# A change to a kernel

A Trainium2 kernel in Tile for eight cores. Each change is traced through the code before it is run; then its result is given, and at the end why.

## The inputs

From the reference program:

~~~python
D_MODEL = 2048
BATCH = 1
SEQ = 256
DEPTH = 2
POOL_WIDTH = D_MODEL // 2
POOL_WINDOWS = (2, 4, 8, 16)
POOL_GROUP = POOL_WIDTH // len(POOL_WINDOWS)
HEAD_DIM = 128
N_HEADS = (D_MODEL - POOL_WIDTH) // HEAD_DIM
N_KV = 2
GROUP_SIZE = N_HEADS // N_KV
ATT_WIDTH = N_HEADS * HEAD_DIM
KV_WIDTH = N_KV * HEAD_DIM
CMP_LEN = 32
CMP_STRIDE = 16
SLC_LEN = 64
SLC_TOPK = 16
WIN = 512
Q_BLOCK = 128
SLC_Q_CHUNK = 32
D_FF = -(-8 * D_MODEL // (3 * 256)) * 256
IN_COLS = POOL_WIDTH + ATT_WIDTH + 6 * KV_WIDTH + 3 * N_HEADS
NORM_EPS = 1e-6
NEG_INF = -1e30
FORCE_BONUS = 1e3
kernel_name = "hymba_pool_nsa_alibi_adaln_block"
_drawn_inputs = setup_float32
def setup_float32(seed: int = 0) -> dict:
    key = jax.random.key(0)
    ks = jax.random.split(key, 17)
    f32 = jnp.float32
    nrm = lambda k, shape, s: jax.random.normal(k, shape, f32) * s
    L = DEPTH
    return {
        "x": nrm(ks[0], (BATCH, SEQ, D_MODEL), 1.0),
        "c": nrm(ks[1], (BATCH, D_MODEL), 1.0),
        "w_ada": nrm(ks[2], (L, D_MODEL, 6 * D_MODEL), 0.5 * D_MODEL ** -0.5),
        "b_ada": nrm(ks[3], (L, 6 * D_MODEL), 0.02),
        "norm_g": 1.0 + nrm(ks[4], (L, 2, D_MODEL), 0.05),
        "w_in": nrm(ks[5], (L, D_MODEL, IN_COLS), D_MODEL ** -0.5),
        "q_gain": 1.0 + nrm(ks[6], (L, HEAD_DIM), 0.05),
        "k_gain": 1.0 + nrm(ks[7], (L, 3, HEAD_DIM), 0.05),
        "pe_cmp": nrm(ks[8], (L, 2, CMP_LEN, HEAD_DIM), 0.5),
        "w_cmp1": nrm(ks[9], (L, 2, CMP_LEN * HEAD_DIM, HEAD_DIM), (CMP_LEN * HEAD_DIM) ** -0.5),
        "w_cmp2": nrm(ks[10], (L, 2, HEAD_DIM, HEAD_DIM), HEAD_DIM ** -0.5),
        "w_pool": nrm(ks[11], (L, len(POOL_WINDOWS), POOL_GROUP, POOL_GROUP), POOL_GROUP ** -0.5),
        "pool_scale": 1.0 + nrm(ks[12], (L, POOL_WIDTH), 0.05),
        "w_out": nrm(ks[13], (L, D_MODEL, D_MODEL), D_MODEL ** -0.5),
        "w_gate_up": nrm(ks[14], (L, D_MODEL, 2 * D_FF), D_MODEL ** -0.5),
        "w_down": nrm(ks[15], (L, D_FF, D_MODEL), D_FF ** -0.5),
    }
def setup_float32(seed=0):
    import zlib
    import numpy as np
    out = dict(_drawn_inputs(seed))
    spreads = {}
    factors = {'q_gain': 8.0, 'k_gain': 8.0, 'pool_scale': 4.175}
    for name, (base, spread) in spreads.items():
        noise = np.random.default_rng([zlib.crc32(name.encode()), seed]).standard_normal(out[name].shape)
        drawn = base * np.exp(spread * noise) if base else spread * noise
        out[name] = __import__('jax').numpy.asarray(drawn.astype(out[name].dtype))
    for name, factor in factors.items():
        out[name] = (out[name] * factor).astype(out[name].dtype)
    return out
def setup_inputs():
    return {k: jnp.asarray(v).astype(jnp.bfloat16) for k, v in setup_float32(0).items()}
~~~

## The kernel

This version passes the check below.

~~~python
import numpy as np
import ml_dtypes
import concourse.bass as bass
from concourse import mybir
ALL = ("core_a", "core_b", "hbm")
AF = mybir.ActivationFunctionType
OP = mybir.AluOpType
AX = mybir.AxisListType
BF = mybir.dt.bfloat16
F32 = mybir.dt.float32
GROUPS = [list(range(8))]
T, D, L = 256, 2048, 2
FF = 704
EPS = 1e-6
NEG = -1e30
BLOCKS = [[0], [1]]
WINDOW_BYTES = 850_000
ORDER = """
O:r0A0,r0B0,kvA0,kvB0,rcA0,rcB0,r1A0,r1B0,yrA0,yrB0 00 01 mA- mB- i0 kA0 kB0 kA0 p0 qA0 kA0 qA0 kB0 kB0 kA0 qA0 qB0
kB0 uA0 qB0 uA0 aA0 qB0 uB0 aA0 aB0 aA0 uA0 uB0 aA0 aB0 uA0 uB0 02 aA0 aB0 uB0 03 aA0 aB0 04 aB0 aB0 oA0 oB0 nA0 nB0
gA0 gA0 gA0 gA0 gA0 gA0 gB0 gA0 gB0 gA0 gB0 gA0 gB0 gA0 gB0 gA0 gB0 gA0 gB0 gB0 dA0 gB0 gB0 dA0 gB0 dA0 gB0 dA0 dA0 05
dB0 dB0 dB0 sA0 dB0 dB0 LD O:r0A1,r0B1,kvA1,kvB1,rcA1,rcB1,r1A1,r1B1,yrA1 10 11 i1 p1 mA0 sB0 12 mB0 13 kA1 qA1 kB1
kA1 kA1 qA1 kB1 kB1 kA1 qA1 qB1 kB1 uA1 qB1 uA1 aA1 qB1 uB1 aA1 aB1 aA1 uA1 uB1 aA1 aB1 uA1 uB1 14 aA1 aB1 uB1 aA1 aB1
15 aB1 aB1 oA1 nA1 oB1 gA1 nB1 gA1 gA1 gA1 gA1 gB1 gA1 gB1 gA1 gB1 gA1 gB1 gA1 gB1 gA1 gB1 gA1 gB1 gA1 gB1 gB1 dA1 gB1
dA1 gB1 gB1 dA1 dA1 dB1 dA1 O:yrB1,frA1,frB1 dB1 dB1 dB1 sA1 dB1 fA1 sB1 fB1
"""
def input_shard_spec():
    return {
        "x": (None, None, ALL),
        "norm_g": (None, None, ALL),
        "w_out": (None, None, ALL),
        "w_down": (None, ALL, None),
        "w_pool": (None, ("core_a", "core_b"), None, "hbm"),
        "pool_scale": (None, ALL),
        "w_cmp1": (None, "core_b", None, None),
        "pe_cmp": (None, "core_b", None, None),
    }
def _tables():
    t = np.arange(T)
    alibi = np.zeros((8, 128, 2, 272), np.float32)
    end = np.arange(15) * 16 + 31
    for h in range(8):
        s = 2.0 ** -(h + 1)
        b = np.where(t[:, None] >= t[None, :], -s * (t[:, None] - t[None, :]), NEG)
        e = np.where(t[:, None] >= end[None, :], -s * (t[:, None] - end[None, :]), NEG)
        full = np.concatenate([b, e, np.zeros((T, 1))], 1)
        alibi[h] = full.reshape(2, 128, 272).transpose(1, 0, 2)
    pool = np.zeros((4, 128, 3, 128), np.float32)
    for gi, w in enumerate((2, 4, 8, 16)):
        lo = np.maximum(t + 1 - w, 0)
        cnt = (t + 1 - lo).astype(np.float32)
        a = ((t[:, None] >= lo[None, :]) & (t[:, None] <= t[None, :])) / cnt[None, :]
        a = a - np.eye(T)
        pool[gi, :, 0] = a[:128, :128]
        pool[gi, :, 1] = a[:128, 128:]
        pool[gi, :, 2] = a[128:, 128:]
    cols = np.zeros((8, 128, 16), np.float32)
    for c in range(8):
        r = c % 4
        isk = r in (0, 2)
        cols[c, :, 0] = -0.5 if isk else 0.0
        cols[c, :, 1] = 1.0 if r == 0 else 0.0
        cols[c, :, 2] = 1.0 if r == 2 else 0.0
        cols[c, :, 3] = 0.0 if isk else 1.0
        cols[c, :, 4] = (np.arange(128) >= 31).astype(np.float32)
        cols[c, :, 5] = 1.0
        cols[c, :, 6] = -0.5
        cols[c, :, 7] = -0.5
        for i in range(3):
            cols[c, 64 + 3 * c + i, 8 + i] = 1.0
    return alibi.astype(ml_dtypes.bfloat16), pool.astype(ml_dtypes.bfloat16), cols
def kernel(tc, ins, outs):
    nc = tc.nc
    out = outs[0]
    alibi_np, pool_np, cols_np = _tables()
    alibi_d = nc.inline_tensor(alibi_np, name="alibi_tab")
    pool_d = nc.inline_tensor(pool_np, name="pool_tab")
    cols_d = nc.inline_tensor(cols_np, name="cols_tab")
    ident_d = nc.inline_tensor(np.eye(128, dtype=np.float32), name="ident_tab")
    identb_d = nc.inline_tensor(np.eye(128, dtype=ml_dtypes.bfloat16), name="identb_tab")
    SYNC = mybir.DependencyInfo(mybir.DependencyClass.Sync, mybir.DependencyReason.DATA)
    stream = []
    def wdma(out_ap, in_ap, cost=1.0):
        d = nc.sync.dma_start(out=out_ap, in_=in_ap)
        n = 2 * cost
        for e in out_ap.shape:
            n *= e
        after = 0
        for prev, pn in reversed(stream):
            if after + n > WINDOW_BYTES:
                tc.add_manual_dep(d.ins, prev.ins.name, SYNC, reason="weight stream window")
                break
            after += pn
        stream.append((d, n))
        return d
    pid = nc.sync.partition_id()
    rr = pid % 4
    gg = pid // 4
    vpid = nc.vector.partition_id()
    cst = tc.sbuf_pool(name="cst", bufs=1)
    wp = tc.sbuf_pool(name="wp", bufs=1)
    ap_ = tc.sbuf_pool(name="act", bufs=1)
    ps_acc = tc.psum_pool(name="ps_acc", bufs=4)
    ps_sm = tc.psum_pool(name="ps_sm", bufs=4)
    with cst as cst, wp as wp, ap_ as act, ps_acc as ps_acc, ps_sm as ps_sm:
        def acc(shape, dt=F32):
            return ps_acc.tile(shape, dt, name="acc", tag="acc")
        def small(shape, dt=F32):
            return ps_sm.tile(shape, dt, name="smps", tag="smps")
        vr = cst.tile([58, 128], BF, name="vr")
        cols = cst.tile([128, 16], F32, name="cols")
        xa = cst.tile([128, 2, 256], BF, name="xa")
        identb = cst.tile([128, 128], BF, name="identb")
        ident = cst.tile([128, 128], F32, name="ident")
        nc.scalar.dma_start(out=vr[0:16, :], in_=ins["c"].rearrange("o (k p) -> (o k) p", p=128))
        nc.scalar.dma_start(out=identb[:], in_=identb_d[:, :])
        nc.scalar.dma_start(out=xa[:], in_=ins["x"][0].rearrange("(t p) f -> p t f", p=128))
        nc.scalar.dma_start(out=ident[:], in_=ident_d[:, :])
        nc.scalar.dma_start(out=vr[40:48, :], in_=ins["norm_g"].rearrange("l i (f p) -> (l i f) p", p=128))
        nc.scalar.dma_start(out=vr[48:50, :], in_=ins["q_gain"][:, :])
        nc.scalar.dma_start(out=vr[50:56, :], in_=ins["k_gain"].rearrange("l i p -> (l i) p"))
        nc.scalar.dma_start(out=vr[56:58, :], in_=ins["pool_scale"][:, :])
        def pid_loads():
            for l in range(L):
                nc.sync.dma_start(
                    out=vr[16 + 12 * l : 28 + 12 * l, :],
                    in_=ins["b_ada"][l : l + 1, :].rearrange("o (j c e) -> (o j) c e", j=6, c=8)[:, bass.ds(pid, 1), :].rearrange(
                        "j c (f p) -> j (c f) p", p=128
                    ),
                )
            nc.sync.dma_start(out=cols[:], in_=cols_d[bass.ds(pid, 1)].rearrange("o p n -> p (o n)"))
        ones = cst.tile([128, 1], BF, name="ones")
        nc.vector.memset(ones[:], 1.0)
        W = [dict() for _ in range(L)]
        def load_ada(l, j):
            t = wp.tile([128, 16, 256], BF, name=f"ada{j}", tag=f"ada{j % 3}")
            src = ins["w_ada"][l, :, bass.ds(pid * 256 + j * 2048, 256)].rearrange("(k p) n -> p k n", p=128)
            for k0, k1 in ((0, 6), (6, 11), (11, 16)):
                wdma(t[:, k0:k1], src[:, k0:k1])
            W[l]["ada", j] = t
        def col(l, o, n):
            return ins["w_in"][l][:, bass.ds(o, n)].rearrange("(k p) n -> p k n", p=128)
        def load_kv(l):
            hg = wp.tile([128, 16, 88], BF, name="w_hg")
            wdma(hg[:, :, 0:64], col(l, (rr // 2) * 256 + gg * 128 + (rr % 2) * 64 + 2048, 64), 2.0)
            wdma(hg[:, :, 64:88], ins["w_in"][l][:, 3584:3608].rearrange("(k p) n -> p k n", p=128), 2.0)
            mn = wp.tile([128, 16, 128], BF, name="w_mn")
            for h in (0, 8):
                wdma(mn[:, h : h + 8], col(l, rr * 256 + gg * 128 + 2560, 128)[:, h : h + 8], 2.0)
            c1 = wp.tile([64, 32, 128], BF, name="w_c1")
            c1s = ins["w_cmp1"][l, 0].rearrange("(l h d) n -> h d l n", l=32, h=2)[bass.ds(rr % 2, 1)].rearrange("h d l n -> d (h l) n")
            if l == 0:
                wdma(pe_raw[0:32, :], pe_src(0))
                wdma(pe_raw[32:64, :], pe_src(1))
            for h in (0, 16):
                wdma(c1[:, h : h + 16], c1s[:, h : h + 16], 2.0)
            W[l].update(hg=hg, mn=mn, c1=c1)
        def load_qu(l):
            wq = wp.tile([128, 16, 128], BF, name="w_q")
            for h in (0, 8):
                wdma(wq[:, h : h + 8], col(l, pid * 128 + 1024, 128)[:, h : h + 8], 2.0)
            c2 = wp.tile([128, 2, 128], BF, name="w_c2")
            wdma(c2[:], ins["w_cmp2"][l].rearrange("i p n -> p i n"))
            if l == 0:
                wdma(alibi[:], alibi_d[bass.ds(pid, 1)].rearrange("o p t n -> p (o t) n"))
                wdma(ptab[:], pool_d[bass.ds(pid // 2, 1)].rearrange("o p t n -> p (o t) n"))
            wu = wp.tile([128, 16, 256], BF, name="w_u")
            wdma(wu[:, 0:8], col(l, (pid // 2) * 256, 256)[:, 0:8])
            wdma(wu[:, 8:16], col(l, (pid // 2) * 256, 256)[:, 8:16])
            wpl = wp.tile([128, 2, 128], BF, name="w_pl")
            wdma(wpl[:], ins["w_pool"][l, 0].rearrange("(k p) n -> p k n", p=128))
            W[l].update(q=wq, u=wu, c2=c2, pl=wpl)
        def load_out(l):
            wo = wp.tile([128, 16, 256], BF, name="w_o")
            src = ins["w_out"][l].rearrange("(k p) n -> p k n", p=128)
            wdma(wo[:, 0:8], src[:, 0:8])
            wdma(wo[:, 8:16], src[:, 8:16])
            W[l]["o"] = wo
        def load_gu(l):
            ts = {}
            for c0, cn, cw in ((0, 256, 256), (256, 448, 512)):
                for h in range(2):
                    t = wp.tile([128, 8, 2, cw], BF, name=f"w_gu{c0}_{h}")
                    for k in range(0, 8, 2):
                        kk = h * 8 + k
                        s = ins["w_gate_up"][l, kk * 128 : (kk + 2) * 128, :].rearrange("(k p) (s c n) -> p k s c n", p=128, s=2, c=8)
                        for q in range(2):
                            wdma(t[:, k : k + 2, q, 0:cn], s[:, :, q, bass.ds(pid, 1), c0 : c0 + cn].rearrange("p k c n -> p k (c n)"))
                    ts[c0, h] = t
            W[l]["gu"] = ts
        def load_down(l):
            ts = []
            last = wp.tile([128, 2048], BF, name="w_dl")
            (nc.gpsimd if l == 0 else nc.vector).memset(last[64:128, :], 0.0)
            wdma(last[0:64, :], ins["w_down"][l, 640:704, :])
            for q in range(4):
                t = wp.tile([128, 5, 512], BF, name=f"w_d{q}")
                src = ins["w_down"][l, 0:640, q * 512 : q * 512 + 512].rearrange("(k p) n -> p k n", p=128)
                wdma(t[:, 0:3], src[:, 0:3])
                wdma(t[:, 3:5], src[:, 3:5])
                ts.append(t)
            W[l]["d"] = (ts, last)
        AT = []
        for b, blk in enumerate(BLOCKS):
            AT.append(cst.tile([128, 6, 128 * len(blk)], BF, name=f"A{b}"))
            nc.gpsimd.memset(AT[b][64:128, 5, :], 0.0)
        for l in range(L):
            load_ada(l, 0)
            if l == 0:
                pid_loads()
            load_ada(l, 1)
            if l == 0:
                pe_raw = cst.tile([64, 64], BF, name="pe_raw")
                def pe_src(i):
                    return ins["pe_cmp"][i, 0].rearrange("l (h d) -> l h d", h=2)[:, bass.ds(rr % 2, 1), :].rearrange("l h d -> l (h d)")
                alibi = cst.tile([128, 2, 272], BF, name="alibi")
                ptab = cst.tile([128, 3, 128], BF, name="ptab")
            load_kv(l)
            load_qu(l)
            load_ada(l, 2)
            load_out(l)
            load_ada(l, 3)
            load_ada(l, 4)
            load_gu(l)
            if l == 0:
                load_down(l)
            load_ada(l, 5)
        vps = small([128, 58], BF)
        nc.tensor.transpose(vps[:], vr[:], identb[0:58, 0:58])
        vc = cst.tile([128, 58], F32, name="vc")
        nc.vector.tensor_copy(vc[:], vps[:])
        th = cst.tile([128, 16], F32, name="cth")
        nc.scalar.activation(th[:], vc[:, 0:16], AF.Tanh, scale=0.5)
        cs = cst.tile([128, 16], F32, name="cs")
        nc.vector.scalar_tensor_tensor(out=cs[:], in0=th[:], scalar=1.0, in1=vc[:, 0:16], op0=OP.add, op1=OP.mult)
        cond = cst.tile([128, 16], BF, name="cond")
        nc.vector.tensor_scalar(out=cond[:], in0=cs[:], scalar1=0.5, scalar2=None, op0=OP.mult)
        qg = cst.tile([128, 2], F32, name="qg")
        nc.vector.tensor_scalar(out=qg[:], in0=vc[:, 48:50], scalar1=128.0**-0.5, scalar2=None, op0=OP.mult)
        mg = cst.tile([128, 2], F32, name="mg")
        for l in range(L):
            k = 50 + 3 * l
            nc.vector.tensor_scalar(out=mg[:, l : l + 1], in0=vc[:, k + 1 : k + 2], scalar1=cols[:, 1:2], scalar2=cols[:, 3:4], op0=OP.mult, op1=OP.add)
            nc.vector.scalar_tensor_tensor(
                out=mg[:, l : l + 1], in0=vc[:, k + 2 : k + 3], scalar=cols[:, 2:3], in1=mg[:, l : l + 1], op0=OP.mult, op1=OP.add
            )
        peT = cst.tile([64, 64], BF, name="peT")
        xps = small([128, 2, 256], BF)
        for tt in range(2):
            for ft in range(2):
                nc.tensor.transpose(xps[:, ft, tt * 128 : tt * 128 + 128], xa[:, tt, ft * 128 : ft * 128 + 128], identb[:])
        X = []
        for b, blk in enumerate(BLOCKS):
            n = 128 * len(blk)
            xt = act.tile([128, 2, n], F32, name=f"x{b}_0")
            nc.vector.tensor_copy(xt[:], xps[:, :, blk[0] * 128 : blk[0] * 128 + n])
            X.append(xt)
        MOD = [dict() for _ in range(L)]
        def ada(l, j):
            w = W[l]["ada", j]
            p = small([128, 2])
            for ft in range(2):
                for k in range(16):
                    nc.tensor.matmul(p[:, ft : ft + 1], lhsT=w[:, k, ft * 128 : ft * 128 + 128], rhs=cond[:, k : k + 1], start=k == 0, stop=k == 15)
            m = cst.tile([128, 2], F32, name=f"mod{l}_{j}")
            c0 = 16 + 12 * l + 2 * j
            nc.vector.tensor_tensor(out=m[:], in0=p[:], in1=vc[:, c0 : c0 + 2], op=OP.add)
            if j in (1, 4):
                g0 = 40 + 4 * l + (0 if j == 1 else 2)
                nc.vector.scalar_tensor_tensor(out=m[:], in0=m[:], scalar=1.0, in1=vc[:, g0 : g0 + 2], op0=OP.add, op1=OP.mult)
            if j == 5:
                nc.vector.tensor_scalar(out=m[:], in0=m[:], scalar1=0.5, scalar2=None, op0=OP.mult)
            MOD[l][j] = m
        SHAPE = dict(
            r0=("rcv0", lambda n: 2 * (n + 1) + n // 64),
            r1=("rcv1", lambda n: 2 * (n + 1) + n // 64),
            kv=("rkv", lambda n: n + 32),
            rc=("b8", lambda n: 2 * n),
            yr=("yr", lambda n: 2 * n),
            fr=("rcv0", lambda n: 2 * n),
        )
        BLK = {}
        def open_block(*keys):
            close_block()
            dst = []
            for nm, b in keys:
                tag, w = SHAPE[nm]
                dst.append(act.tile([128, 8, w(128 * len(BLOCKS[b]))], BF, name=f"{nm}_{b}", tag=f"{tag}_{b}"))
            ctx = tc.collective(replica_groups=GROUPS, shared_outs=[d[:] for d in dst], sems=len(keys))
            cc = ctx.__enter__()
            BLK["ctx"], BLK["cc"] = ctx, cc
            for k, d, sem in zip(keys, dst, cc.sems):
                BLK[k] = (d, sem)
        def close_block():
            ctx = BLK.pop("ctx", None)
            if ctx is not None:
                ctx.__exit__(None, None, None)
        def gather(key, src):
            dst, sem = BLK.pop(key)
            cc = BLK["cc"]
            inc = cc.remote_dma_broadcast_einops(
                dst[:].bitcast(mybir.dt.uint16), src.bitcast(mybir.dt.uint16), remote_sem=sem, repeat="R p f -> S p R f")
            cc.wait_inc(sem, inc, acquire=[dst[:]])
            return dst
        def alltoall(key, src):
            dst, sem = BLK.pop(key)
            cc = BLK["cc"]
            inc = cc.remote_dma_broadcast_einops(dst[:], src, remote_sem=sem, rearrange="R p S f -> S p R f")
            cc.wait_inc(sem, inc, acquire=[dst[:]])
            return dst
        def rsq(p, m, scale, expo, nm):
            n = p.shape[0]
            t = act.tile([n, m], F32, name=f"{nm}_ms")
            nc.vector.tensor_scalar(out=t[:], in0=p, scalar1=scale, scalar2=EPS, op0=OP.mult, op1=OP.add)
            o = act.tile([n, m], F32, name=f"{nm}_rs")
            nc.gpsimd.tensor_tensor(out=o[:], in0=t[:], in1=expo, op=OP.pow)
            return o
        def bcast(r, blk_n, nm, psum=None):
            p = small([128, 128 * blk_n])
            for i in range(blk_n):
                nc.tensor.matmul(p[:, i * 128 : i * 128 + 128], lhsT=r[:, i : i + 1].to_broadcast([128, 128]), rhs=ident[:], start=True, stop=True)
            return p
        def norm_send(l, b, which):
            nb = len(BLOCKS[b])
            n = 128 * nb
            xt = X[b]
            w = 2 * (n + 1)
            wt = w + 2 * nb
            snd = act.tile([128, wt], BF, name=f"snd{b}")
            sv = snd[:, 0:w].rearrange("p (f n) -> p f n", f=2)
            gp, sh = MOD[l][1 if which == 0 else 4], MOD[l][0 if which == 0 else 3]
            sq = act.tile([128, 2, n], BF, name=f"xsq{b}")
            nc.scalar.activation(sq[:], xt[:], AF.Square)
            p = small([128, nb])
            for i in range(nb):
                for ft in range(2):
                    nc.tensor.matmul(p[:, i : i + 1], lhsT=sq[:, ft, i * 128 : i * 128 + 128], rhs=ones[:], start=ft == 0, stop=ft == 1)
            for ft in range(2):
                nc.vector.tensor_scalar(out=sv[:, ft, 0:n], in0=xt[:, ft, :], scalar1=gp[:, ft : ft + 1], scalar2=None, op0=OP.mult)
            nc.vector.tensor_copy(sv[:, :, n : n + 1], sh[:].rearrange("p (f o) -> p f o", o=1))
            nc.vector.tensor_copy(snd[:, w:wt].bitcast(F32), p[:])
            R[b] = gather((f"r{which}", b), snd[:])
        def rstd(b, which):
            nb = len(BLOCKS[b])
            n = 128 * nb
            rcv = R[b]
            w = 2 * (n + 1)
            ss = act.tile([128, nb], F32, name=f"ss{b}")
            nc.vector.tensor_reduce(out=ss[:], in_=rcv[:, :, w : w + 2 * nb].bitcast(F32).rearrange("p r t -> p t r"), axis=AX.X, op=OP.add)
            r = rsq(ss[:], nb, 1.0 / D, cols[:, 6 : 6 + nb], f"x{b}")
            yield
            bp = bcast(r, nb, "x")
            bc = act.tile([128, n], F32, name=f"rbc{which}_{b}", tag=f"rbc_{b}")
            nc.scalar.copy(bc[:], bp[:])
            BC[b] = bc
        def ktile(rcv, k, n):
            r, ft = k // 2, k % 2
            return rcv[:, r, ft * (n + 1) : ft * (n + 1) + n + 1]
        def proj_mm(b, lhs, m):
            n = 128 * len(BLOCKS[b])
            p = acc([128, n + 1])
            for k in range(16):
                nc.tensor.matmul(p[0:m, :], lhsT=lhs(k), rhs=ktile(R[b], k, n), start=k == 0, stop=k == 15)
            return p
        def proj_ev(b, p, m, nm):
            n = 128 * len(BLOCKS[b])
            bias = act.tile([128, 1], F32, name=f"{nm}_b{b}")
            nc.vector.tensor_copy(bias[0:m], p[0:m, n : n + 1])
            t = act.tile([128, n], F32, name=f"{nm}_t{b}", tag={"u0": f"hg_t{b}", "u1": f"mn_t{b}", "q": f"gs{b}_0"}.get(nm, f"{nm}_t{b}"))
            nc.vector.tensor_tensor(out=t[0:m], in0=p[0:m, 0:n], in1=BC[b][0:m, :], op=OP.mult)
            return t, bias
        def headnorm(t, bias, b, gain, expo, dst, nm):
            nb = len(BLOCKS[b])
            n = 128 * nb
            sq = act.tile([128, n], BF, name=f"{nm}_sq{b}")
            nc.scalar.activation(sq[:], t[:], AF.Square, bias=bias[:])
            yield
            p = small([128, nb])
            for i in range(nb):
                nc.tensor.matmul(p[:, i : i + 1], lhsT=sq[:, i * 128 : i * 128 + 128], rhs=ones[:], start=True, stop=True)
            r = rsq(p[:], nb, 1.0 / 128, expo, f"{nm}{b}")
            m = t
            nc.vector.tensor_scalar(out=m[:], in0=t[:], scalar1=bias[:], scalar2=None, op0=OP.add)
            yield
            bp = bcast(r, nb, nm)
            nc.vector.scalar_tensor_tensor(out=dst, in0=m[:], scalar=gain, in1=bp[:], op0=OP.mult, op1=OP.mult)
        def pe_bias(l):
            if l == 0:
                peps = small([64, 64], BF)
                nc.tensor.transpose(peps[:], pe_raw[:], identb[0:64, 0:64])
                nc.vector.tensor_copy(peT[:], peps[:])
            p = small([128, 1])
            for i in range(32):
                nc.tensor.matmul(p[:], lhsT=W[l]["c1"][:, i, :], rhs=peT[:, 32 * l + i : 32 * l + i + 1], start=i == 0, stop=i == 31)
            t = act.tile([128, 1], F32, name="hidpe")
            nc.vector.tensor_copy(t[:], p[:])
            KV[l]["hidpe"] = t
        KV = [dict() for _ in range(L)]
        R, BC = {}, {}
        def dims(b):
            n = 128 * len(BLOCKS[b])
            if len(BLOCKS) == 1:
                return n, 0, 15
            return (n, 0, 7) if b == 0 else (n, 7, 15)
        def kv_stage(l, b):
            n, jl, jh = dims(b)
            nb = n // 128
            t0 = BLOCKS[b][0] * 128
            nj = jh - jl
            kvw = n + 32
            kch = KV[l]["kch"]
            snd = act.tile([128, kvw], BF, name=f"kvs{b}")
            if 2 * nj < 32:
                nc.gpsimd.memset(snd[:, n + 2 * nj : kvw], 0.0)
            rs = rstd(b, 0)
            next(rs)
            ph = proj_mm(b, lambda k: W[l]["hg"][:, k, :], 88)
            pm = proj_mm(b, lambda k: W[l]["mn"][:, k, :], 128)
            for _ in rs:
                pass
            tm, bm = proj_ev(b, pm, 128, "mn")
            hn = headnorm(tm, bm, b, mg[:, l : l + 1], expo2[:, 0:nb], snd[:, 0:n], "mn")
            next(hn)
            t, bias = proj_ev(b, ph, 88, "hg")
            nc.scalar.activation(kch[:, t0 : t0 + n], t[0:64, :], AF.Identity, bias=bias[0:64])
            yield
            next(hn)
            yield
            hp = small([128, nj])
            for i in range(32):
                nc.tensor.matmul(
                    hp[:], lhsT=W[l]["c1"][:, i, :], rhs=kch[:, i + 16 * jl : i + 16 * (jh - 1) + 1 : 16], start=i == 0, stop=i == 31
                )
            nc.vector.tensor_scalar(
                out=snd[:, n : n + 2 * nj].bitcast(F32), in0=hp[:], scalar1=KV[l]["hidpe"][:], scalar2=0.5, op0=OP.add, op1=OP.mult
            )
            gr = act.tile([128, n], F32, name=f"gr{b}")
            nc.vector.tensor_scalar(out=gr[64:88, :], in0=t[64:88, :], scalar1=bias[64:88], scalar2=None, op0=OP.add)
            yield
            for _ in hn:
                pass
            KV[l]["rk", b] = gather(("kv", b), snd[:])
            gp = small([128, nb, 3])
            for i in range(nb):
                nc.tensor.matmul(gp[:, i, :], lhsT=gr[64:88, i * 128 : i * 128 + 128], rhs=cols[64:88, 8:11], start=True, stop=True)
            gt = act.tile([128, nb, 3], F32, name=f"gt{b}")
            nc.scalar.activation(gt[:], gp[:], AF.Tanh, scale=0.5)
            gates = act.tile([128, nb, 3], F32, name=f"gates{b}")
            nc.vector.tensor_scalar(out=gates[:], in0=gt[:], scalar1=1.0, scalar2=0.5, op0=OP.add, op1=OP.mult)
            if BLOCKS[b][0] == 0:
                nc.vector.tensor_scalar(out=gates[:, 0, 0:1], in0=gates[:, 0, 0:1], scalar1=cols[:, 4:5], scalar2=None, op0=OP.mult)
            KV[l]["gates", b] = gates
        def q_stage(l, b):
            nb = len(BLOCKS[b])
            n = 128 * nb
            s2 = act.tile([128, 2 * n], BF, name=f"s2_{b}")
            KV[l]["s2", b] = s2
            pq = proj_mm(b, lambda k: W[l]["q"][:, k, :], 128)
            tq, bq = proj_ev(b, pq, 128, "q")
            qT = act.tile([128, n], BF, name=f"qT{b}")
            KV[l]["qT", b] = qT
            hn = headnorm(tq, bq, b, qg[:, l : l + 1], cols[:, 6 : 6 + nb], qT[:], "q")
            next(hn)
            yield
            next(hn)
            yield
            for _ in hn:
                pass
        def u_stage(l, b):
            nb = len(BLOCKS[b])
            n = 128 * nb
            s2 = KV[l]["s2", b]
            pu0 = proj_mm(b, lambda k: W[l]["u"][:, k, 0:128], 128)
            uT = act.tile([128, 2, n], BF, name=f"uT{b}")
            tu, bu = proj_ev(b, pu0, 128, "u0")
            nc.scalar.activation(uT[:, 0, :], tu[:], AF.Identity, bias=bu[:])
            yield
            pu1 = proj_mm(b, lambda k: W[l]["u"][:, k, 128:256], 128)
            tu, bu = proj_ev(b, pu1, 128, "u1")
            nc.scalar.activation(uT[:, 1, :], tu[:], AF.Identity, bias=bu[:])
            yield
            zp = small([128, nb, 128])
            for i in range(nb):
                for ct in range(2):
                    nc.tensor.matmul(zp[:, i, :], lhsT=uT[:, ct, i * 128 : i * 128 + 128], rhs=W[l]["pl"][:, ct, :], start=ct == 0, stop=ct == 1)
            z = act.tile([128, nb, 128], BF, name=f"z{b}")
            nc.scalar.copy(z[:], zp[:])
            KV[l]["z", b] = z
            yield
            pp = small([128, n])
            for i, tt in enumerate(BLOCKS[b]):
                o = pp[:, i * 128 : i * 128 + 128]
                zt = zfind(l, tt)
                if tt == 0:
                    nc.tensor.matmul(o, lhsT=zt, rhs=ptab[:, 0, :], start=True, stop=True)
                else:
                    nc.tensor.matmul(o, lhsT=zfind(l, 0), rhs=ptab[:, 1, :], start=True, stop=False)
                    nc.tensor.matmul(o, lhsT=zt, rhs=ptab[:, 2, :], start=False, stop=True)
            nc.vector.tensor_scalar(out=s2[:, 0:n], in0=pp[:], scalar1=vc[:, 56 + l : 57 + l], scalar2=None, op0=OP.mult)
        def zfind(l, tt):
            for b, blk in enumerate(BLOCKS):
                if tt in blk:
                    return KV[l]["z", b][:, blk.index(tt), :]
        def kfind(l, kt):
            for b, blk in enumerate(BLOCKS):
                if kt in blk:
                    return KV[l]["kv", b], KV[l]["v", b], blk.index(kt)
        def attend(l, b):
            n, jl, jh = dims(b)
            nj = jh - jl
            nb = n // 128
            s2, gates, qT, kcT = KV[l]["s2", b], KV[l]["gates", b], KV[l]["qT", b], KV[l]["kcT"]
            rk = KV[l]["rk", b]
            kv = act.tile([128, 4, n + 32], BF, name=f"kvg{b}")
            nc.vector.tensor_copy(
                kv[:].bitcast(mybir.dt.uint16), rk[:].bitcast(mybir.dt.uint16)[:, bass.ds((vpid // 4) * 4, 4), :]
            )
            KV[l]["kv", b] = kv
            v = act.tile([128, nb, 2, 128], BF, name=f"v{b}")
            KV[l]["v", b] = v
            hv = kv[:, :, n : n + 2 * nj].bitcast(F32)
            hs = act.tile([128, 2, nj], F32, name=f"hs{b}")
            nc.vector.tensor_tensor(out=hs[:], in0=hv[:, 0:4:2, :], in1=hv[:, 1:4:2, :], op=OP.add)
            th = act.tile([128, 2, nj], F32, name=f"hth{b}")
            nc.scalar.activation(th[:], hs[:], AF.Tanh)
            hb = act.tile([128, 2, nj], BF, name=f"hb{b}")
            nc.vector.scalar_tensor_tensor(out=hb[:], in0=th[:], scalar=1.0, in1=hs[:], op0=OP.add, op1=OP.mult)
            SP = {}
            for i, tt in enumerate(BLOCKS[b]):
                nk = tt + 1
                sp = acc([128, 2, nk * 128])
                SP[i] = sp
                for s in range(2):
                    nc.tensor.matmul(sp[:, s, :], lhsT=identb[:], rhs=alibi[:, tt, 0 : nk * 128], start=True, stop=False)
                    for kt in range(nk):
                        kk, _, ki = kfind(l, kt)
                        nc.tensor.matmul(
                            sp[:, s, kt * 128 : kt * 128 + 128],
                            lhsT=qT[:, i * 128 : i * 128 + 128],
                            rhs=kk[:, 2 * s, ki * 128 : ki * 128 + 128],
                            start=False,
                            stop=kt == nk - 1,
                        )
            NM, SM, PP = {}, {}, {}
            for i, tt in enumerate(BLOCKS[b]):
                NM[i] = act.tile([128, 3], F32, name=f"nm{tt}")
                nc.vector.tensor_reduce(out=NM[i][:, 1:3], in_=SP[i][:], axis=AX.X, op=OP.max, negate=True)
            yield
            vps_ = small([128, nb, 2, 128], BF)
            for i in range(nb):
                for s in range(2):
                    nc.tensor.transpose(vps_[:, i, s, :], kv[:, 1 + 2 * s, i * 128 : i * 128 + 128], identb[:])
            kp = small([128, nj])
            nc.tensor.matmul(kp[:], lhsT=W[l]["c2"][:, 0, :], rhs=hb[:, 0, :], start=True, stop=True)
            ksq = act.tile([128, nj], BF, name=f"ksq{b}")
            nc.scalar.activation(ksq[:], kp[:], AF.Square)
            kf = act.tile([128, nj], F32, name=f"kf{b}")
            nc.vector.tensor_copy(kf[:], kp[:])
            vp = small([nj, 128])
            nc.tensor.matmul(vp[:], lhsT=hb[:, 1, :], rhs=W[l]["c2"][:, 1, :], start=True, stop=True)
            for i, tt in enumerate(BLOCKS[b]):
                nk = tt + 1
                SM[i] = act.tile([128, 3], F32, name=f"sm{tt}")
                PP[i] = act.tile([128, 2, nk * 128], BF, name=f"P{tt}")
                for s in range(2):
                    nc.scalar.activation(PP[i][:, s, :], SP[i][:, s, :], AF.Exp, bias=NM[i][:, 1 + s : 2 + s], accum_out=SM[i][:, 1 + s : 2 + s])
            nc.vector.tensor_copy(v[:], vps_[:])
            vcm = act.tile([nj, 128], BF, name=f"vcm{b}")
            nc.vector.tensor_copy(vcm[:], vp[:])
            KV[l]["cmp"].append((vcm, jl, jh))
            yield
            ss_ = small([nj, 1])
            nc.tensor.matmul(ss_[:], lhsT=ksq[:], rhs=ones[:], start=True, stop=True)
            r = rsq(ss_[:], 1, 1.0 / 128, cols[0:nj, 6:7], f"kc{b}")
            yield
            bp = small([128, nj])
            nc.tensor.matmul(bp[:], lhsT=r[:].to_broadcast([nj, 128]), rhs=ident[0:nj, 0:nj], start=True, stop=True)
            nc.vector.scalar_tensor_tensor(out=kcT[:, jl:jh], in0=kf[:], scalar=vc[:, 50 + 3 * l : 51 + 3 * l], in1=bp[:], op0=OP.mult, op1=OP.mult)
            for i, tt in enumerate(BLOCKS[b]):
                nk = tt + 1
                njt = 7 if (len(BLOCKS) == 2 and b == 0) else 15
                cmps = KV[l]["cmp"][: (1 if njt == 7 else None)]
                P, sm, nm = PP[i], SM[i], NM[i]
                cp = small([128, 16])
                nc.tensor.matmul(cp[:, 0:njt], lhsT=identb[:], rhs=alibi[:, tt, 256 : 256 + njt], start=True, stop=False)
                nc.tensor.matmul(cp[:, 0:njt], lhsT=qT[:, i * 128 : i * 128 + 128], rhs=kcT[:, 0:njt], start=False, stop=True)
                nc.vector.tensor_reduce(out=nm[:, 0:1], in_=cp[:, 0:njt], axis=AX.X, op=OP.max, negate=True)
                Pc = act.tile([128, 16], BF, name=f"Pc{tt}")
                nc.scalar.activation(Pc[:, 0:njt], cp[:, 0:njt], AF.Exp, bias=nm[:, 0:1], accum_out=sm[:, 0:1])
                w = act.tile([128, 3], F32, name=f"w{tt}")
                nc.vector.reciprocal(w[:, 1:3], sm[:, 1:3])
                nc.vector.tensor_tensor(out=w[:, 1:3], in0=w[:, 1:3], in1=gates[:, i, 1:3], op=OP.mult)
                for s in range(2):
                    nc.vector.tensor_scalar(out=P[:, s, :], in0=P[:, s, :], scalar1=w[:, 1 + s : 2 + s], scalar2=None, op0=OP.mult)
                nc.vector.reciprocal(w[:, 0:1], sm[:, 0:1])
                nc.vector.tensor_tensor(out=w[:, 0:1], in0=w[:, 0:1], in1=gates[:, i, 0:1], op=OP.mult)
                nc.vector.tensor_scalar(out=Pc[:, 0:njt], in0=Pc[:, 0:njt], scalar1=w[:, 0:1], scalar2=None, op0=OP.mult)
                yield
                tp = small([128, 2 * nk + len(cmps), 128], BF)
                for s in range(2):
                    for kt in range(nk):
                        nc.tensor.transpose(tp[:, s * nk + kt, :], P[:, s, kt * 128 : kt * 128 + 128], identb[:])
                for ci, (_, a0, a1) in enumerate(cmps):
                    nc.tensor.transpose(tp[0 : a1 - a0, 2 * nk + ci, :], Pc[:, a0:a1], identb[:])
                PT = act.tile([128, 2 * nk, 128], BF, name=f"PT{tt}")
                nc.vector.tensor_copy(PT[:], tp[:, 0 : 2 * nk, :])
                PTc = act.tile([16, len(cmps), 128], BF, name=f"PTc{tt}")
                for ci, (_, a0, a1) in enumerate(cmps):
                    nc.scalar.copy(PTc[0 : a1 - a0, ci, :], tp[0 : a1 - a0, 2 * nk + ci, :])
                yield
                op_ = small([128, 128])
                first = True
                for s in range(2):
                    for kt in range(nk):
                        _, vv, vi = kfind(l, kt)
                        nc.tensor.matmul(op_[:], lhsT=vv[:, vi, s, :], rhs=PT[:, s * nk + kt, :], start=first, stop=False)
                        first = False
                for ci, (vcm_, a0, a1) in enumerate(cmps):
                    nc.tensor.matmul(op_[:], lhsT=vcm_[:], rhs=PTc[0 : a1 - a0, ci, :], start=False, stop=ci == len(cmps) - 1)
                nc.scalar.copy(s2[:, n + i * 128 : n + i * 128 + 128], op_[:])
            KV[l]["rc", b] = gather(("rc", b), s2[:])
        def out_stage(l, b):
            n = 128 * len(BLOCKS[b])
            rc = KV[l]["rc", b]
            p = acc([128, 2, n])
            for ft in range(2):
                for s in range(2):
                    for r in range(8):
                        nc.tensor.matmul(
                            p[:, ft, :],
                            lhsT=W[l]["o"][:, s * 8 + r, ft * 128 : ft * 128 + 128],
                            rhs=rc[:, r, s * n : s * n + n],
                            start=s == 0 and r == 0,
                            stop=s == 1 and r == 7,
                        )
            xn = act.tile([128, 2, n], F32, name=f"x{b}_1")
            g1 = MOD[l][2]
            for ft in range(2):
                nc.vector.scalar_tensor_tensor(out=xn[:, ft, :], in0=p[:, ft, :], scalar=g1[:, ft : ft + 1], in1=X[b][:, ft, :], op0=OP.mult, op1=OP.add)
            X[b] = xn
        def tails(l, h, k):
            t = W[l]["gu"][256, h]
            nc.scalar.copy(t[:, k : k + 4, 0, 448:512], t[:, k : k + 4, 1, 384:448])
        def gu_stage(l, b):
            n = 128 * len(BLOCKS[b])
            A = AT[b]
            KV[l]["A", b] = A
            gu = W[l]["gu"]
            rs = rstd(b, 1)
            next(rs)
            for i in range(6):
                p = acc([128, 2, n + 1])
                m = 128 if i < 5 else 64
                for h in range(2 if i < 5 else 1):
                    for k in range(16):
                        g = gu[0 if i < 2 else 256, k // 8]
                        c0 = i * 128 if i < 2 else i * 128 - 256
                        lhs = g[:, k % 8, h if i < 5 else 0, c0 : c0 + 128]
                        nc.tensor.matmul(p[:, h, :], lhsT=lhs, rhs=ktile(R[b], k, n), start=k == 0, stop=k == 15)
                    if h == 0 and i < 5:
                        yield
                if i == 0:
                    for _ in rs:
                        pass
                bc = BC[b]
                bb = act.tile([128, 3], F32, name=f"gub{b}", tag=f"gub{b}_{i % 2}")
                gs = act.tile([128, 2, n], F32, name=f"gs{b}", tag=f"gs{b}_{i % 2}")
                if i < 5:
                    nc.vector.tensor_copy(bb[:, 0:2], p[:, :, n])
                    nc.vector.tensor_tensor(out=gs[:], in0=p[:, :, 0:n], in1=bc[:].rearrange("p (o n) -> p o n", o=1).to_broadcast([128, 2, n]), op=OP.mult)
                else:
                    nc.vector.tensor_copy(bb[0:m, 0:1], p[0:m, 0, n : n + 1])
                    nc.vector.tensor_copy(bb[0:m, 1:2], p[64 : 64 + m, 0, n : n + 1])
                    nc.vector.tensor_tensor(out=gs[0:m, 0, :], in0=p[0:m, 0, 0:n], in1=bc[0:m, :], op=OP.mult)
                    nc.vector.tensor_tensor(out=gs[0:m, 1, :], in0=p[64 : 64 + m, 0, 0:n], in1=bc[64 : 64 + m, :], op=OP.mult)
                nc.vector.tensor_scalar(out=bb[0:m, 2:3], in0=bb[0:m, 0:1], scalar1=0.5, scalar2=None, op0=OP.mult)
                th = act.tile([128, n], F32, name=f"th{b}", tag=f"th{b}_{i % 2}")
                nc.scalar.activation(th[0:m], gs[0:m, 0, :], AF.Tanh, scale=0.5, bias=bb[0:m, 2:3])
                gb = gs[:, 0, :]
                nc.scalar.activation(gb[0:m], gs[0:m, 0, :], AF.Identity, bias=bb[0:m, 0:1])
                if b == 0 and 2 <= i < 4:
                    tails(l, i - 2, 0)
                    tails(l, i - 2, 4)
                yield
                nc.vector.scalar_tensor_tensor(out=th[0:m], in0=th[0:m], scalar=1.0, in1=gb[0:m], op0=OP.add, op1=OP.mult)
                nc.vector.scalar_tensor_tensor(out=A[0:m, i, :], in0=gs[0:m, 1, :], scalar=bb[0:m, 1:2], in1=th[0:m], op0=OP.add, op1=OP.mult)
        def down_stage(l, b):
            n = 128 * len(BLOCKS[b])
            A = KV[l]["A", b]
            snd = act.tile([128, 8, 2 * n], BF, name=f"ys{b}", tag=f"b8_{b}")
            d, last = W[l]["d"]
            for s in range(8):
                p = acc([128, 2 * n])
                for ft in range(2):
                    for k in range(6):
                        c0 = s * 256 + ft * 128
                        lhs = d[c0 // 512][:, k, c0 % 512 : c0 % 512 + 128] if k < 5 else last[:, c0 : c0 + 128]
                        nc.tensor.matmul(p[:, ft * n : ft * n + n], lhsT=lhs, rhs=A[:, k, :], start=k == 0, stop=k == 5)
                if s % 2:
                    nc.scalar.copy(snd[:, s, :], p[:])
                else:
                    nc.vector.tensor_copy(snd[:, s, :], p[:])
                if s % 2:
                    yield
            KV[l]["yr", b] = alltoall(("yr", b), snd[:])
        def sum_stage(l, b):
            n = 128 * len(BLOCKS[b])
            rc = KV[l]["yr", b]
            p = acc([128, 2 * n])
            for r in range(8):
                nc.tensor.matmul(p[:], lhsT=identb[:], rhs=rc[:, r, :], start=r == 0, stop=r == 7)
            xn = act.tile([128, 2, n], F32, name=f"x{b}_0")
            g2 = MOD[l][5]
            for ft in range(2):
                nc.vector.scalar_tensor_tensor(
                    out=xn[:, ft, :], in0=p[:, ft * n : ft * n + n], scalar=g2[:, ft : ft + 1], in1=X[b][:, ft, :], op0=OP.mult, op1=OP.add
                )
            X[b] = xn
        def final(b):
            nb = len(BLOCKS[b])
            snd = act.tile([128, nb, 256], BF, name=f"fs{b}", tag=f"b8_{b}")
            for i in range(nb):
                p = small([128, 256])
                for ft in range(2):
                    nc.tensor.transpose(p[:, ft * 128 : ft * 128 + 128], X[b][:, ft, i * 128 : i * 128 + 128], ident[:])
                nc.vector.tensor_copy(snd[:, i, :], p[:])
            FIN[b] = gather(("fr", b), snd[:].rearrange("p t f -> p (t f)"))
        FIN = {}
        def store(b):
            for i, tt in enumerate(BLOCKS[b]):
                eng = nc.sync if b % 2 == 0 else nc.scalar
                eng.dma_start(
                    out=out[0, tt * 128 : tt * 128 + 128, :].rearrange("p (r f) -> p r f", r=8),
                    in_=FIN[b][:, :, i * 256 : i * 256 + 256],
                )
        expo2 = cst.tile([128, 2], F32, name="expo2")
        for i in range(2):
            nc.vector.tensor_copy(expo2[:, i : i + 1], cols[:, 0:1])
        def warm(n):
            p = small([128, 512])
            for _ in range(n):
                nc.tensor.matmul(p[:], lhsT=identb[:], rhs=xa[:].rearrange("p t f -> p (t f)"), start=True, stop=True)
        def run(g, n=1000):
            for _ in range(n):
                try:
                    next(g)
                except StopIteration:
                    return
        def go(seq, **gens):
            for w in seq.split():
                if w[0] == "w":
                    warm(int(w[1:]))
                elif w[:2] == "O:":
                    open_block(*((k[:2], "AB".index(k[2])) for k in w[2:].split(",")))
                elif w[0] in "0123456789":
                    ada(int(w[0]), int(w[1]))
                elif w in gens and callable(gens[w]):
                    gens[w]()
                else:
                    w, _, n = w.partition("*")
                    run(gens[w], int(n or 1))
            for w, g in gens.items():
                if not callable(g):
                    for _ in g:
                        raise ValueError(f"stage {w} was left unfinished")
        def begin(l):
            KV[l]["kch"] = act.tile([64, 256], BF, name="kch")
            KV[l]["kcT"] = act.tile([128, 16], BF, name="kcT")
            KV[l]["cmp"] = []
        E = mybir.EngineType
        with tc.manual_schedule(engines={E.PE, E.DVE, E.Activation, E.Pool}):
            gens = {}
            for l in range(L):
                for x, b in (("A", 0), ("B", 1)):
                    for nm, fn in dict(k=kv_stage, q=q_stage, u=u_stage, a=attend, g=gu_stage, d=down_stage).items():
                        gens[f"{nm}{x}{l}"] = fn(l, b)
                    gens[f"o{x}{l}"] = lambda l=l, b=b: out_stage(l, b)
                    gens[f"n{x}{l}"] = lambda l=l, b=b: norm_send(l, b, 1)
                    gens[f"s{x}{l}"] = lambda l=l, b=b: sum_stage(l, b)
                    gens[f"m{x}{l}"] = lambda l=l, b=b: norm_send(l + 1, b, 0)
                    gens[f"f{x}{l}"] = lambda b=b: final(b)
                gens[f"p{l}"] = lambda l=l: pe_bias(l)
                gens[f"i{l}"] = lambda l=l: begin(l)
            gens["LD"] = lambda: load_down(1)
            gens["mA-"] = lambda: norm_send(0, 0, 0)
            gens["mB-"] = lambda: norm_send(0, 1, 0)
            go(ORDER, **gens)
            close_block()
            store(0)
            store(1)
~~~

## The check

Each version is built for the chip and then run in the instruction-level simulator with its race detector on. The run must end, and the outputs must be finite and agree with the reference within bounds. A version can fail by a data race, a semaphore race, a deadlock, NaN or inf, wrong values, a read of memory that it has not written, or a refusal by the build. The simulator fills memory that was never written with NaN and refuses most reads of bytes that still belong to an earlier tile. Tile gives a tile its slot at its first write; tiles of one tag take their slots in the order in which the code first writes them, while other ready work may be reordered; a deadlock over slots is found when the kernel is built. The race detector takes semaphore waits and drains, with what follows from them, as order. Queue order serves between TensorE's matmuls and transposes, except in the row-tile case below; on another engine it does not order a compute instruction's write after an earlier compute instruction's read, whatever the distance. It also counts as data races, when nothing orders them, two engines on one PSUM bank and 32-partition quadrant, reads included; two matmuls from different row tiles of one tiling mode into one bank and quadrant; and two Pool instructions in which different Q7 cores both read or both write the same 16 partitions, the cores being counted from each operand's start partition. A wait on an engine's compute instruction covers its earlier compute instructions. Most reads of SBUF or PSUM bytes last written under another tensor's name are refused, padding included.

## Change 1, to the kernel above

~~~diff
--- before.py
+++ after.py
@@ -16,13 +16,14 @@
 BLOCKS = [[0], [1]]
 WINDOW_BYTES = 850_000
 ORDER = """
-O:r0A0,r0B0,kvA0,kvB0,rcA0,rcB0,r1A0,r1B0,yrA0,yrB0 00 01 mA- mB- i0 kA0 kB0 kA0 p0 qA0 kA0 qA0 kB0 kB0 kA0 qA0 qB0
-kB0 uA0 qB0 uA0 aA0 qB0 uB0 aA0 aB0 aA0 uA0 uB0 aA0 aB0 uA0 uB0 02 aA0 aB0 uB0 03 aA0 aB0 04 aB0 aB0 oA0 oB0 nA0 nB0
-gA0 gA0 gA0 gA0 gA0 gA0 gB0 gA0 gB0 gA0 gB0 gA0 gB0 gA0 gB0 gA0 gB0 gA0 gB0 gB0 dA0 gB0 gB0 dA0 gB0 dA0 gB0 dA0 dA0 05
-dB0 dB0 dB0 sA0 dB0 dB0 LD O:r0A1,r0B1,kvA1,kvB1,rcA1,rcB1,r1A1,r1B1,yrA1 10 11 i1 p1 mA0 sB0 12 mB0 13 kA1 qA1 kB1
-kA1 kA1 qA1 kB1 kB1 kA1 qA1 qB1 kB1 uA1 qB1 uA1 aA1 qB1 uB1 aA1 aB1 aA1 uA1 uB1 aA1 aB1 uA1 uB1 14 aA1 aB1 uB1 aA1 aB1
-15 aB1 aB1 oA1 nA1 oB1 gA1 nB1 gA1 gA1 gA1 gA1 gB1 gA1 gB1 gA1 gB1 gA1 gB1 gA1 gB1 gA1 gB1 gA1 gB1 gA1 gB1 gB1 dA1 gB1
-dA1 gB1 gB1 dA1 dA1 dB1 dA1 O:yrB1,frA1,frB1 dB1 dB1 dB1 sA1 dB1 fA1 sB1 fB1
+O:r0A0,r0B0,kvA0,kvB0,rcA0,rcB0,r1A0,r1B0,yrA0 00 01 mA- mB- i0 w6 kA0 kB0 kA0 qA0 p0 kA0 qA0 kB0 qB0 kA0 qA0 kB0 qB0
+uB0 kB0 uB0 aA0 qB0 aA0 uB0 uA0 aA0 aB0 uA0 aA0 aB0 uA0 02 aA0 uA0 uB0 aB0 aA0 04 aB0 03 aB0 aB0 oA0 w2 nA0 oB0 w3 nB0
+w2 gA0 gA0 gA0 gA0 gA0 gA0 gA0 gA0 gA0 gA0 gA0 gA0 gB0 gB0 gB0 gB0 gB0 gB0 dA0 dA0 dA0 dA0 dA0
+O:r0A1,yrB0,kvA1,r0B1,rcA1,kvB1,r1A1 10 gB0 gB0 11 gB0 gB0 gB0 gB0 05 sA0 dB0 mA0 dB0 dB0 dB0 i1 kA1 qA1 kA1 dB0 LD p1
+kA1 uA1 kA1 uA1 qA1 sB0 uA1 qA1 uA1 12 mB0 aA1 aA1 aA1 w1 aA1 kB1 aA1 qB1 kB1 aA1 kB1 uB1 kB1 qB1 uB1 qB1 14 uB1 13
+uB1 oA1 aB1 aB1 nA1 O:rcB1,r1B1,yrB1,yrA1,frB1,frA1 aB1 w3 aB1 w3 aB1 gA1 aB1 gA1 gA1 gA1 oB1 gA1 gA1 nB1 gA1 gA1 gA1
+gA1 gA1 gB1 gB1 gB1 gA1 gB1 gB1 gB1 gB1 gB1 gB1 gB1 gB1 gB1 dA1 dA1 dB1 dB1 dB1 dB1 dB1 dA1 dA1 dA1 15 sB1 w1 fB1 sA1
+w1 fA1
 """
 def input_shard_spec():
     return {
~~~

### Trace

1. Only the `ORDER` string changes. By hunk line:
   - Block 1 drops `yrB0` (nine keys). `w6` is added; `qA0` moves before `p0`, `uB0` before `uA0`, `04` before `03`; `w2`/`w3` are added. All of `gA0` runs ahead of `gB0`.
   - Block 2 opens after `dA0`, in the middle of `gB0`, with seven keys: tags rcv0_0, yr_1, rkv_0, rcv0_1, b8_0, rkv_1, rcv1_0.
   - `LD` moves after the first layer-1 tokens, and `aA1` runs ahead of `kB1`.
   - Block 3 opens in the middle of `aB1` with six keys: tags b8_1, rcv1_1, yr_1, yr_0, rcv0_1, rcv0_0.
   - `fB1` runs before `fA1`.

2. Token counts. Are all generators exhausted, given `raise ValueError(... "was left unfinished")`? Tokens needed are the yields plus one: k 4, q 3, u 4, a 6, g 5·2+1+1 = 12, d 5.
   - Layer 0: kA, kB 4; qA, qB 3; uA, uB 4; aA, aB 6; gA 12; gB 6+2+4 = 12; dA 5; dB 1+3+1 = 5.
   - Layer 1: kA 2+2, kB 4, qA 3, qB 3, uA 4, uB 4, aA 6, aB 2+4 = 6; gA 1+3+2+3+2+1 = 12; gB 3+9 = 12; dA 2+3; dB 5.
   - Every generator ends.

3. Keys. Does `BLK.pop(key)` find each key, and is each consumed before its block closes?
   - Block 1 is used by mA-, mB-, kA0(4), kB0(4), aA0(6), aB0(6), nA0, nB0, dA0(5).
   - Block 2 is used by mA0, dB0(5), kA1(4), mB0, aA1(6), kB1(4), nA1. That is exactly the listed order, and `nA1` is the token before the next `O:`.
   - Block 3 is used by aB1(6), nB1, dB1(5), dA1(5), fB1, fA1, again as listed.
   - No key is missing and none is left over.

4. Receive tags have one slot each. Does an opened destination wait on a tile that is read later in code?
   - Block 2: `r0A1` and `r0B1` follow the uA0 and uB0 projections; `r1A1` follows gA0(12). `r1B0`, still read by gB0, has tag rcv1_1, which block 2 does not open. rcA1 on b8_0 follows rcA0 (oA0) and ysA0, whose alltoall is emitted in dA0(5) just before. kvA1/kvB1 follow the copies in aA0(1)/aB0(1). yr_1 is fresh.
   - Block 3: rcB1 follows ysB0 (sent at dB0(5)); r1B1 follows gB0(12); yrB1 follows sB0, yrA1 follows sA0. frA1 and frB1 reuse rcv0, whose last readers are the second u segments. uA1(2) and uB1(2) both precede this `O:`.
   - The old tiles' accessors all come earlier, so no slot cycle forms.

5. gB0 reads r1B0 after block 1 closes. Is a gathered buffer still usable? Its `cc.wait_inc(..., acquire=[dst[:]])` was emitted in nB0. Only a new tile in rcv1_1 could overwrite it, and that comes in block 3, after gB0(12). Printed code shows no write by the close itself.

6. Mutable dictionaries. `R[b]`, `BC[b]` and `X[b]` are looked up when a segment is emitted.
   - gB0 uses R[1] until its 11th token, and mB0 replaces it afterwards.
   - uA1 ends before nA1, uB1 before nB1. rbc_1 is rewritten in kB1(1), long after gB0.
   - sA0 precedes mA0, sB0 precedes mB0, and oB1 precedes nB1. All lookups give the intended tile.

7. Shared `proj_ev` tags. u0 takes `hg_t{b}`, last read by `gr` in k segment 3; u1 takes `mn_t{b}`, last read at the end of headnorm in k segment 4.
   - uB0(1) follows kB0(3); uB0(2) follows kB0(4). uA0 follows kA0(4).
   - Layer 1: `kA1(3) uA1(1) kA1(4) uA1(2)` and `kB1(3) uB1(1) kB1(4) qB1(2) uB1(2)`. Both are just in order.
   - q takes gs{b}_0: qA1(1) and qB1(1) come after gA0 and gB0. This closes.

8. Producers before first reads.
   - `hidpe`: p0 precedes kA0(3), p1 precedes kA1(3).
   - s2's first half: uA0(4) precedes the gather in aA0(6), uB0(4) precedes aB0(6), and likewise in layer 1. uB0(4) needs z of A from uA0(3), which is earlier.
   - `cmp`: aA appends before aB in both layers. kcT[0:7] from aA(4) precedes aB(4).
   - aA1 running before kB1 reads block 0 only: `njt` is 7 and kt is 0. kB1(3) reads kch from column 112, and kA1(1) wrote the A half.

9. Modulations. 02 precedes oA0; 04 and 03 precede nA0; 05 precedes sA0; 10 and 11 precede mA0; 12 precedes oA1; 14 and 13 precede nA1; 15 precedes sB1. None is read before `MOD` is set.

10. Weight slots. Could the stream lock against the new compute order? Tag ada0 holds l0j0, l0j3, l1j0, l1j3; ada2 holds l0j2, l0j5, l1j2, l1j5.
    - l1j0 waits on 03, l1j1 on 04, l1j2 on 05, l1j3 on 10, l1j4 on 11, l1j5 on 12. Each waited-for token stands earlier on TensorE than the user of the waiting load.
    - 10 and 11 now come before 05, but l0j5 is streamed before l1j0, and l1j0 does not wait on 05.
    - kv(1), qu(1) and out(1) wait on layer-0 readers already passed; gu(1) waits at the latest on gB0(11), before gA1(1).
    - `LD` adds a Vector memset of `w_dl`, whose old readers end at dB0(4), before it. Its DMAs follow ada5 of layer 1 in the window, which waits on 12, ahead of dA1. No cycle.

11. PSUM. No `smps` tile lives across a yield; attend segment 2 holds three at most. `acc` keeps SP between aB(1) and aB(2), and one tile per g generator between its h halves. aB1(2) ends before gA1(1), so at most two stay live, with four slots. gB0(6) ends after evacuation, so dA0 starts with none held.

12. `warm`: `p = small([128, 512])` is 2048 bytes, one bank; lhsT `identb` and rhs `xa` are bf16 in SBUF, both fully loaded by DMA. Each matmul is start and stop over full rows. Nothing reads the tile. Could its reuse race? The earlier tile's reader is waited for before the slot is reused, and the next writer is TensorE, where the Trainium skill says matmuls complete in program order. The neighbouring K=7 or K=8 matmuls use another tiling mode, so the row-tile rule does not apply between them and warm.

13. Tails and A. The ACT copies of gA segments i=2 and i=3 precede gB's i=5 (gB1's 11th token). gB1 writes AT[1] after dB0's reads; gA1 writes AT[0] after dA0's. Final: fs1 on b8_1 follows ysB1, fs0 follows ysA1, and both stores come after fB1 and fA1. Arithmetic within each stage is unchanged, and no new tag appears.

14. Weighing: no fault was found. The riskiest new access is gB0 reading r1B0 across the block change, closed by rcv1_1 being absent from block 2's `O:` line. Next is frA1/frB1 opened early, closed by uA1(2) and uB1(2) standing before it. The internals of `tc.collective` are not printed and keep some doubt. The forecast is a pass.

Verdict before the run: it passes the check (chance of passing: 87 in 100).

### Result

The version passed the check.

## Why change 1 passed

A near version deadlocked:

~~~text
concourse.bass_interp.DeadlockException: Deadlock detected!
Tile u0_t1_2711 (needed by I-2712, InstTensorTensor from kernel.py::371) is waiting for a slot of tag 'hg_t1' of pool 'act' (bufs=1); all of that tag's slots are held by hg_t1_2656.
If the tiles on a line above must be live at the same time, raise bufs= for their tag or give some of them another tag.
Core 0, ins I-2713, InstActivation from kernel.py::477 deadlocked waiting for instruction I-2712, InstTensorTensor from kernel.py::371 to complete in instruction I-2713
[cut]
~~~

From that version to this one:

~~~diff
--- before.py
+++ after.py
@@ -17,12 +17,12 @@
 WINDOW_BYTES = 850_000
 ORDER = """
-O:r0A0,r0B0,kvA0,kvB0,rcA0,rcB0,r1A0,r1B0,yrA0 00 01 mA- mB- i0 w6 kA0 kB0 qB0 qA0 qB0 kA0 kB0 p0 qA0 kA0 uA0 kA0 qB0
-qA0 02 kB0 uA0 aA0 kB0 aA0 uA0 uB0 aA0 uA0 uB0 aA0 aB0 04 aA0 aB0 aA0 aB0 uB0 03 aB0 uB0 w1 aB0 oA0 aB0 w1 nA0 w6 oB0
-gA0 gA0 nB0 gA0 gA0 gA0 gA0 gA0 gA0 gA0 gA0 gA0 gA0 gB0 gB0 gB0 dA0 05 dA0 dA0 10 dA0 dA0
-O:r0A1,kvA1,yrB0,r0B1,rcA1,kvB1,r1A1 gB0 gB0 gB0 gB0 gB0 sA0 i1 p1 gB0 gB0 gB0 gB0 11 mA0 dB0 dB0 dB0 kA1 qA1 kA1 kA1
-qA1 dB0 kA1 dB0 LD qA1 12 uA1 uA1 sB0 aA1 uA1 aA1 mB0 uA1 aA1 13 aA1 14 aA1 kB1 aA1 qB1 uB1 kB1 kB1 qB1 uB1 oA1 kB1
-qB1 uB1 nA1 O:rcB1,r1B1,yrA1,yrB1,frA1,frB1 uB1 w6 aB1 aB1 gA1 aB1 gA1 aB1 gA1 aB1 gA1 aB1 gA1 gA1 gA1 gA1 gA1 gA1 gA1
-gA1 oB1 dA1 nB1 dA1 dA1 gB1 gB1 gB1 gB1 gB1 gB1 gB1 gB1 gB1 gB1 gB1 gB1 dA1 dA1 15 dB1 dB1 dB1 dB1 dB1 sA1 w1 fA1 w1
-sB1 w1 fB1
+O:r0A0,r0B0,kvA0,kvB0,rcA0,rcB0,r1A0,r1B0,yrA0 00 01 mA- mB- i0 w6 kA0 kB0 kA0 qA0 p0 kA0 qA0 kB0 qB0 kA0 qA0 kB0 qB0
+uB0 kB0 uB0 aA0 qB0 aA0 uB0 uA0 aA0 aB0 uA0 aA0 aB0 uA0 02 aA0 uA0 uB0 aB0 aA0 04 aB0 03 aB0 aB0 oA0 w2 nA0 oB0 w3 nB0
+w2 gA0 gA0 gA0 gA0 gA0 gA0 gA0 gA0 gA0 gA0 gA0 gA0 gB0 gB0 gB0 gB0 gB0 gB0 dA0 dA0 dA0 dA0 dA0
+O:r0A1,yrB0,kvA1,r0B1,rcA1,kvB1,r1A1 10 gB0 gB0 11 gB0 gB0 gB0 gB0 05 sA0 dB0 mA0 dB0 dB0 dB0 i1 kA1 qA1 kA1 dB0 LD p1
+kA1 uA1 kA1 uA1 qA1 sB0 uA1 qA1 uA1 12 mB0 aA1 aA1 aA1 w1 aA1 kB1 aA1 qB1 kB1 aA1 kB1 uB1 kB1 qB1 uB1 qB1 14 uB1 13
+uB1 oA1 aB1 aB1 nA1 O:rcB1,r1B1,yrB1,yrA1,frB1,frA1 aB1 w3 aB1 w3 aB1 gA1 aB1 gA1 gA1 gA1 oB1 gA1 gA1 nB1 gA1 gA1 gA1
+gA1 gA1 gB1 gB1 gB1 gA1 gB1 gB1 gB1 gB1 gB1 gB1 gB1 gB1 gB1 dA1 dA1 dB1 dB1 dB1 dB1 dB1 dA1 dA1 dA1 15 sB1 w1 fB1 sA1
+w1 fA1
 """
 def input_shard_spec():
~~~

The easiest place to break is the shared scratch slot in `proj_ev`: `"u0": f"hg_t{b}"` and `"u1": f"mn_t{b}"` put the pool-branch tiles on the tags of the kv stage, and pool `act` has `bufs=1`. `kv_stage` reads its `hg` tile until its third token (`gr`, `in0=t[64:88, :]`) and its `mn` tile until the fourth, where `headnorm` finishes. So uB1(1) must stand after kB1(3), and uB1(2) after kB1(4).

The passing string has `kB1 aA1 qB1 kB1 aA1 kB1 uB1 kB1 qB1 uB1`, which meets both. Layer 0 and block A also meet them.

The near version has `kB1 aA1 qB1 uB1 kB1 kB1 qB1 uB1 oA1 kB1`. Its uB1(1) comes after kB1(1) only. The message names the result: `u0_t1_2711` waits for tag `hg_t1`, held by `hg_t1_2656`, whose later reader is issued behind the waiting instruction. That reader (`gr`) and the waiting `tensor_tensor` of `proj_ev` are both Vector instructions, `tc.manual_schedule` names `E.DVE`, and the deadlock shows that the reader did not move ahead. Its uB1(2) also precedes kB1(4), a second conflict on `mn_t1` that the printed part of the message does not name (not run separately).

The deciding rule is the one-slot tag, from the code and the message. The pass settles nothing about the chip.

The trace in hindsight. The forecast was right. Step 7 decided it: it gives "kB1(3) uB1(1) kB1(4) qB1(2) uB1(2)", and the near version breaks exactly that order. Step 14 ranks the r1B0 buffer as riskiest, yet the near run shows the `hg_t1` slot to be the fragile place; both were closed in the trace.

The pass settles, for the simulator, the doubt about `tc.collective`, whose internals are not printed: gB0 may read r1B0 after block 1 closes. It also settles the slot and weight-stream orders of steps 4 and 10. Step 5 rested on the unprinted close.

To carry over. When a schedule string is reordered and stages share a one-buffer tag, count each generator's tokens and check that the borrowing stage's first write comes after the token holding the owner's last read.
